# A change to a kernel

A Trainium2 kernel in raw Bass. Each change is traced through the code before it is run; then its result is given, and at the end why.

## The inputs

From the reference program:

~~~python
D_MODEL = 1024
BATCH = 1
SEQ = 256
DEPTH = 4
CHUNK = 64
N_MIXERS = 3
HEAD_DIM = 64
N_HEADS = D_MODEL // HEAD_DIM
FOX_BLOCK = 128
B_LEFT_CHUNKS = 8
REL_CLIP = 128
C_KV_HEADS = N_HEADS // 8
C_GROUP = N_HEADS // C_KV_HEADS
C_WINDOW = 128
C_LEFT_CHUNKS = C_WINDOW // CHUNK - 1
ROPE_THETA = 10000.0
D_FF = 2816
CONV_WIDTH = 3
PLE_DIM = 256
EPS = 1e-6
FORGET_BIAS = 4.0
N_A = (DEPTH + 2) // 3
N_B = (DEPTH + 1) // 3
N_C = DEPTH // 3
kernel_name = "hybrid_streaming_fox_relpos_swa_convffn"
_drawn_inputs = setup_inputs
def setup_inputs(seed: int = 0) -> dict:
    key = jax.random.key(seed)
    ks = jax.random.split(key, 24)
    f32 = jnp.float32
    D = D_MODEL
    nrm = lambda k, shape, s: jax.random.normal(k, shape, f32) * s
    gain = lambda k, shape: 1.0 + 0.05 * jax.random.normal(k, shape, f32)
    c_cols = D + 2 * C_KV_HEADS * HEAD_DIM
    return {
        "x": nrm(ks[0], (BATCH, SEQ, D), 1.0),
        "p": nrm(ks[1], (DEPTH, BATCH, SEQ, PLE_DIM), 1.0),
        "attn_norm": gain(ks[2], (DEPTH, D)),
        "w_in_a": nrm(ks[3], (N_A, D, 3 * D + N_HEADS), D ** -0.5),
        "b_f": FORGET_BIAS + 0.5 * jax.random.normal(ks[4], (N_A, N_HEADS), f32),
        "qn_a": gain(ks[5], (N_A, HEAD_DIM)),
        "kn_a": gain(ks[6], (N_A, HEAD_DIM)),
        "w_in_b": nrm(ks[7], (N_B, D, 3 * D), D ** -0.5),
        "rel_bias": nrm(ks[8], (N_B, 2 * REL_CLIP + 1, N_HEADS), 0.5),
        "qn_b": gain(ks[9], (N_B, HEAD_DIM)),
        "kn_b": gain(ks[10], (N_B, HEAD_DIM)),
        "w_in_c": nrm(ks[11], (N_C, D, c_cols), D ** -0.5),
        "sinks": nrm(ks[12], (N_C, N_HEADS), 0.5),
        "qn_c": gain(ks[13], (N_C, HEAD_DIM)),
        "kn_c": gain(ks[14], (N_C, HEAD_DIM)),
        "w_o": nrm(ks[15], (DEPTH, D, D), D ** -0.5),
        "ffn_norm": gain(ks[16], (DEPTH, D)),
        "w_up": nrm(ks[17], (DEPTH, D, 2 * D_FF), D ** -0.5),
        "conv_w": nrm(ks[18], (DEPTH, CONV_WIDTH, 2 * D_FF), CONV_WIDTH ** -0.5),
        "conv_b": nrm(ks[19], (DEPTH, 2 * D_FF), 0.01),
        "w_down": nrm(ks[20], (DEPTH, D_FF, D), D_FF ** -0.5),
        "ple_norm": gain(ks[21], (DEPTH, D)),
        "w_ple_gate": nrm(ks[22], (DEPTH, D, D), D ** -0.5),
        "w_ple_proj": nrm(ks[23], (DEPTH, PLE_DIM, D), PLE_DIM ** -0.5),
    }
def setup_inputs(seed=0):
    import zlib
    import numpy as np
    out = dict(_drawn_inputs(seed))
    spreads = {}
    factors = {'qn_a': 3.612,
     'kn_a': 4.14,
     'qn_b': 8.0,
     'kn_b': 8.0,
     'sinks': 8.0,
     'qn_c': 8.0,
     'kn_c': 8.0,
     'conv_b': 4.768,
     'ple_norm': 3.917}
    for name, (base, spread) in spreads.items():
        noise = np.random.default_rng([zlib.crc32(name.encode()), seed]).standard_normal(out[name].shape)
        drawn = base * np.exp(spread * noise) if base else spread * noise
        out[name] = __import__('jax').numpy.asarray(drawn.astype(out[name].dtype))
    for name, factor in factors.items():
        out[name] = (out[name] * factor).astype(out[name].dtype)
    return out
~~~

## The kernel

This version passes the check below. Parts that the changes do not touch are left out, as marked.

~~~python
from contextlib import ExitStack
import concourse.bass as bass
from concourse import mybir
import numpy as np
F32 = mybir.dt.float32
F32R = mybir.dt.float32r
ALU = mybir.AluOpType
ACT = mybir.ActivationFunctionType
AX = mybir.AxisListType
P = 128
D = 1024
SEQ = 256
DEPTH = 4
TT = SEQ // P
KC = D // P
HEADS = 16
# ... lines 17 to 23 left out
FOX, REL, SWA = 0, 1, 2
MIXER = [i % 3 for i in range(DEPTH)]
# ... lines 26 to 35 left out
for _m in MIXER:
# ... lines 37 to 51 left out
FIRST_BLOCK = [sum(len(BLOCKS[m]) for m in MIXER[:i]) for i in range(DEPTH)]
ITEMS = {m: [s for s in SEQUENCE[m] if b[s[0]][0] != "v"] for m, b in BLOCKS.items()}
VS = {m: [s for s in SEQUENCE[m] if "v" in b[s[0]][0]] for m, b in BLOCKS.items()}
FIRST_ITEM = [sum(len(ITEMS[m]) for m in MIXER[:i]) for i in range(DEPTH)]
FIRST_V = [sum(len(VS[m]) for m in MIXER[:i]) for i in range(DEPTH)]
# ... lines 57 to 59 left out
PAIRS = HEADS // 2
# ... lines 61 to 66 left out
STEP_ITEMS = {FOX: {1: (6, 7)}, REL: {1: (6, 7)}, SWA: {2: (4,), 3: (5,)}}
RSTD_ORDER = {FOX: range(8), REL: range(8), SWA: (0, 2, 1, 3, 4, 5)}
STEP_O = {FOX: {6: ((0, 0),), 7: ((1, 0),), 8: ((0, 1), (1, 1))},
          SWA: {6: ((0, 0),), 8: ((1, 0), (0, 1)), 9: ((1, 1),), 10: ((2, 0),)}}
STEP_O[REL] = STEP_O[FOX]
O_TAIL = {FOX: ((2, 0), (2, 1), (3, 0), (3, 1)), SWA: ((2, 1), (3, 0), (3, 1))}
O_TAIL[REL] = O_TAIL[FOX]
BEFORE_STEP_V = {FOX: {2: (1,)}, REL: {2: (1,)}, SWA: {}}
# ... lines 75 to 81 stand in the diff
    return len(BLOCKS[m]) - 1
def item_heads(m, block):
    return 2 if BLOCKS[m][block][0] == "kv" else 8
def pieces(m):
    return [(i, g, t) for i in range(2, len(BLOCKS[m])) for g in range(BLOCKS[m][i][2]) for t in range(TT)]
class Chain:
    def __init__(self, engine, sem):
        self.engine, self.sem, self.n = engine, sem, 0
    def inc(self, ins):
        ins.then_inc(self.sem, 1)
        self.n += 1
    def wait(self):
        self.engine.wait_ge(self.sem, self.n)
def over_units(engine, first, count, body, peel=False):
# ... lines 96 to 109 left out
def trunk(nc, weights, x_in, p_in, gains, smalls, gainT_in, bf_in, conv, wf_in, rel_in, ident_in, consts_in, out):
    with ExitStack() as ctx:
        sb = lambda name, shape, dt=F32, c=ctx: c.enter_context(nc.sbuf_tensor(name, shape, dt))
# ... lines 113 to 131 left out
        p_hi = sb("p_hi", [P, 2, SEQ], F32R)
        p_lo = sb("p_lo", [P, 2, SEQ], F32R)
# ... lines 134 to 139 left out
        den = sb("den", [P, 2, HEADS])
        esink = sb("esink", [P, 2, HEADS])
        bf = sb("bf", [HEADS, 2])
        sel = sb("sel", [P, HEADS], F32R)
        cum = sb("cum", [P, SEQ], F32R)
        with ExitStack() as ffn:
            gT_hi = sb("gT_hi", [P, FC, SEQ], F32R, ffn)
            gT_lo = sb("gT_lo", [P, FC, SEQ], F32R, ffn)
# ... lines 148 to 155 stand in the diff
        kT_lo = sb("kT_lo", [P, HEADS // 2, SEQ], F32R)
        v_hi = sb("v_hi", [P, TT, D], F32R)
        v_lo = sb("v_lo", [P, TT, D], F32R)
        pT_hi = sb("pT_hi", [P, 2, 2, 3 * P], F32R)
        pT_lo = sb("pT_lo", [P, 2, 2, 3 * P], F32R)
        qn = sb("qn", [P, 3, 512])
        with ExitStack() as only_fox:
            fz = sb("fz", [HEADS, SEQ], F32, only_fox)
            fe = sb("fe", [HEADS, SEQ], F32, only_fox)
            fmin = sb("fmin", [HEADS, SEQ], F32, only_fox)
        with ExitStack() as only_swa:
            rope_c = sb("rope_c", [P, 512], F32, only_swa)
            rope_s = sb("rope_s", [P, 2, 512], F32, only_swa)
            qr = sb("qr", [P, TT, HEADS], F32, only_swa)
# ... lines 170 to 175 stand in the diff
        sc_tok = tok_row[:, 512:512 + 4 * 3 * P].rearrange("p (b n) -> p b n", b=4)
        sc_gain = gain[:, 0:2 * 3 * P].rearrange("p (b n) -> p b n", b=2)
        def sc(m, h):
            slot = h % SC[m]
            return sc_tok[:, slot, :] if slot < 4 else sc_gain[:, slot - 4, :]
        bank = [ctx.enter_context(nc.psum_tensor(f"bank{i}", [P, 512], F32)) for i in range(8)]
        acc, aux = bank[:4], bank[4:]
# ... lines 183 to 196 left out
        def rstd_count(L, i):
            return FIRST_ITEM[L] + RSTD_ORDER[MIXER[L]].index(i) + 1
# ... lines 199 to 218 left out
        p_landed = sem("p_landed")
# ... lines 220 to 258 left out
        p_ready = sem("p_ready")
        rden_ready = sem("rden_ready")
# ... lines 261 to 270 left out
        esink_ready = sem("esink_ready")
# ... lines 272 to 279 left out
        ps_hi = sem("ps_hi")
        ps_ready = sem("ps_ready")
# ... lines 282 to 294 left out
        def wait_block(engine, L, i, t):
            if t == 0:
                engine.wait_ge(in_done, FIRST_BLOCK[L] + i + 1)
            else:
                engine.wait_ge(unit_used, FIRST_IN[L] + sum(b[2] for b in BLOCKS[MIXER[L]][:i + 1]))
# ... lines 300 to 308 left out
        def item_gain(L, i):
            which = 0 if BLOCKS[MIXER[L]][ITEMS[MIXER[L]][i][0]][0] == "q" else 1
# ... lines 311 to 313 left out
        def _(sp):
# ... lines 315 to 329 left out
            for t in range(TT):
                for b in range(2):
                    c = slice(b * 512, (b + 1) * 512)
# ... lines 333 to 337 left out
        def _(act):
            own = Chain(act, act_own)
            def split_hi(u, slot, half, first=False, halves=(0, 1)):
                for q in halves:
# ... lines 342 to 345 left out
                    nc.scalar.activation(w_hi[:, slot, q * HALF:(q + 1) * HALF], w_raw[:, raw, :], ACT.Copy).then_inc(hi_ready, 1)
            def split_next(u):
                if u + RING < UNITS:
                    split_hi(u + RING, u % RING, half_of(u + RING))
            def split_half(first, j):
                u = first + j // 2 + RING
                split_hi(u, u % RING, half_of(u), halves=(j % 2,))
            def split_looped(u, slot, half, k):
                split_hi(u + RING, slot, lambda q: (half(q)[0], half(q)[1] + 2 * RING // RAW))
            def square(n, t):
                for b in range(2):
                    c = slice(b * 512, (b + 1) * 512)
# ... lines 358 to 364 left out
            def round_hT(n, t):
                for b in range(2):
                    act.wait_ge(tr_done, 4 * n + 2 * t + b + 1)
                    nc.scalar.activation(hT_hi[:, 4 * b:4 * b + 4, t * P:(t + 1) * P],
                                         row_bank(n, t, b)[:, :].rearrange("p (c s) -> p c s", c=4),
                                         ACT.Copy).then_inc(hT_hi_ready, 1)
# ... lines 371 to 375 left out
            def norm(n, units, before=None, between=None):
                units = list(units)
                if before:
                    before(0)
                    split_half(units[0], 0)
                    square(n, 0)
                    split_half(units[0], 1)
# ... lines 383 to 406 left out
            round_hT(0, 1)
            split_hi(3, 3, half_of(3), first=True)
            act.wait_ge(small_landed, 80)
            nc.scalar.activation(wf_hi[:], wf_raw[:], ACT.Copy).then_inc(wf_hi_ready, 1)
            nc.scalar.activation(nsink[:], sink, ACT.Copy, scale=-1.0).then_inc(sink_ready, 1)
            act.wait_ge(consts_landed, 16)
            nc.scalar.activation(sel[:], sel_raw, ACT.Copy).then_inc(sel_ready, 1)
# ... lines 414 to 421 stand in the diff
                        act.wait_ge(qk_tr, n + 1)
                        hi, _, c, k = item_place(m, i)
                        t = ITEMS[m][i][1]
                        nc.scalar.activation(hi[:, c:c + k, t * P:(t + 1) * P],
                                             item_bank(m, i)[:, 0:k * P].rearrange("p (c s) -> p c s", c=k),
                                             ACT.Copy, scale=1.0 if m == SWA else item_gain(L, i)).then_inc(qkT_hi_ready, 1)
                def evacuate_item(i):
# ... lines 429 to 434 left out
                    nc.scalar.activation(qn[:, n % 3, 0:cols], src[:, 0:cols], ACT.Copy).then_inc(raw_ready, 1)
# ... lines 436 to 438 left out
                    if BLOCKS[m][blk][0] == "kv":
                        for twice in range(2):
                            ins = nc.scalar.activation(
                                v_hi[:, t, 0:256].rearrange("p (h c d) -> p h c d", c=2, d=HD)[:, :, twice, :],
                                src[:, P:2 * P].rearrange("p (h d) -> p h d", d=HD), ACT.Copy)
                        ins.then_inc(v_hi_ready, 1)
                def evacuate_v(j):
# ... lines 446 to 448 left out
                    nc.scalar.activation(v_hi[:, t, c * 512:(c + 1) * 512], in_bank(blk, t)[:, :], ACT.Copy).then_inc(v_hi_ready, 1)
                def gate_logs():
                    act.wait_ge(f_z, L // 3 + 1)
                    own.inc(nc.scalar.activation(fe[:], fz[:], ACT.Abs))
                    own.wait()
                    own.inc(nc.scalar.activation(fe[:], fe[:], ACT.Exp, scale=-1.0))
                    own.wait()
                    nc.scalar.activation(fe[:], fe[:], ACT.Ln, bias=1.0).then_inc(f_ln, 1)
                def round_cum():
                    act.wait_ge(cum_sum, L // 3 + 1)
                    act.wait_ge(cum_zero, 1)
                    nc.scalar.activation(cum[HD:HD + HEADS, :], fz[:], ACT.Copy)
                    nc.scalar.activation(cum[0:HEADS, :], fz[:], ACT.Copy).then_inc(cum_hi_ready, 1)
                if L == 0:
                    act.wait_ge(gainT_ready, 3)
                first = FIRST_IN[L]
                evacuate_item(0)
# ... lines 466 to 478 stand in the diff
                    evacuate_item(3)
                    split_next(first + 3)
                    copy_items(0)
                    if m == FOX:
                        gate_logs()
                    copy_items(1)
                    if m == FOX:
                        round_cum()
                    split_next(first + 4)
                    copy_items(2)
# ... lines 489 to 491 left out
                    copy_items(3)
                    split_next(first + 6)
                    evacuate_item(6)
                    copy_items(4)
                    evacuate_item(7)
                    split_next(first + 7)
                    copy_items(5)
                def exps(h):
                    g = HEADS * L + h
                    for qb in range(2):
# ... lines 502 to 506 left out
                        nc.scalar.activation(sc(m, h)[:, c0:c1], sc(m, h)[:, c0:c1], ACT.Exp,
                                             bias=nmax[:, qb, h:h + 1], scale=qr[:, qb, h:h + 1] if m == SWA else -1.0,
                                             accum_out=den[:, qb, h:h + 1]).then_inc(p_ready, 1)
                def sink_exps(pair):
                    act.wait_ge(esum_ready, pair + 1)
                    hs = slice(2 * pair, 2 * pair + 2)
                    nc.scalar.activation(esink[:, :, hs], esink[:, :, hs], ACT.Exp).then_inc(esink_ready, 1)
                def round_pT(h):
# ... lines 515 to 517 left out
                    if PAIRS * L + pair >= 2:
                        act.wait_ge(pv_done, PAIRS * L + pair - 1)
                    nc.scalar.activation(pT_hi[:, pair % 2, h % 2, :], pt_bank(h)[:, 0:3 * P], ACT.Copy).then_inc(pt_hi_ready, 1)
                def round_o(pair):
                    act.wait_ge(pv_done, PAIRS * L + pair + 1)
# ... lines 523 to 526 left out
                    for e in range(2):
                        r = slice(e * HD, (e + 1) * HD)
                        ins = nc.scalar.activation(hT_hi[r, pair, :], value_bank(pair)[r, e * SEQ:(e + 1) * SEQ], ACT.Copy)
                    ins.then_inc(o_hi_ready, 1)
                for s in range(PAIRS + LAG[m] + 2):
                    for j in BEFORE_STEP_V[m].get(s, ()):
                        evacuate_v(j)
                    if m == SWA:
# ... lines 535 to 540 stand in the diff
                            sink_exps(s)
                    if s < PAIRS:
                        exps(2 * s)
                        exps(2 * s + 1)
                    if m != SWA and s >= LAG[m] + 2:
                        round_o(s - LAG[m] - 2)
                    if m == SWA and s == 0:
                        evacuate_item(5)
                    for j in STEP_V[m].get(s, ()):
                        evacuate_v(j)
# ... lines 551 to 559 stand in the diff
                split_next(FIRST_O[L] + 1)
                split_next(FIRST_O[L] + 2)
                square(n1, 0)
                square(n1, 1)
                act.wait_ge(ple_first, L + 1)
                for b in range(2):
                    nc.scalar.activation(pp[:, 0, b * 512:(b + 1) * 512], ple_banks[b][:, :], ACT.Copy).then_inc(pp_first, 1)
                round_hT(n1, 0)
                split_half(FIRST_O[L] + 3, 0)
                round_hT(n1, 1)
                split_half(FIRST_O[L] + 3, 1)
                split_next(FIRST_PLE[L])
                def up_unit(u, slot, half, k):
# ... lines 573 to 585 left out
                    nc.scalar.activation(gT_hi[:, k, :], gate_c[:, b, :], ACT.Copy).then_inc(gT_hi_ready, 1)
# ... lines 587 to 597 left out
        def _(dve):
            own = Chain(dve, dve_own)
            def split_lo(u, slot, half, halves=(0, 1)):
                for q in halves:
                    dve.wait_ge(hi_ready, u * 2 + (q + 1))
                    cols = slice(q * HALF, (q + 1) * HALF)
                    nc.vector.tensor_tensor(w_lo[:, slot, cols], w_raw[:, half(q)[0], :], w_hi[:, slot, cols].bitcast(F32),
                                            ALU.subtract).then_inc(lo_ready, 1)
            def split_next(u):
                if u + RING < UNITS:
                    split_lo(u + RING, u % RING, half_of(u + RING))
            def split_half(first, j):
                u = first + j // 2 + RING
                split_lo(u, u % RING, half_of(u), halves=(j % 2,))
            def split_looped(u, slot, half, k):
                split_lo(u + RING, slot, half)
            def add_tile(n, t):
                for b in range(2):
                    c = slice(b * 512, (b + 1) * 512)
                    wait_tile(dve, n - 1, t, b)
                    nc.vector.tensor_tensor(x[:, t, c], x[:, t, c], row_bank(n, t, b)[:, :], ALU.add).then_inc(x_ready, 1)
            def add_gated(L, t):
                for b in range(2):
                    c = slice(b * 512, (b + 1) * 512)
# ... lines 622 to 625 left out
                    own.inc(nc.vector.tensor_tensor(tok[:, t, c], tok[:, t, c], pp[:, t, c], ALU.mult))
                    own.wait()
                    nc.vector.tensor_tensor(x[:, t, c], x[:, t, c], tok[:, t, c], ALU.add).then_inc(x_ready, 1)
            def normalise(n, t):
# ... lines 630 to 634 left out
                for b in range(2):
                    c = slice(b * 512, (b + 1) * 512)
                    nc.vector.scalar_tensor_tensor(tok[:, t, c], x[:, t, c], rstd[:, t:t + 1], gain[:, c],
                                                   ALU.mult, ALU.mult).then_inc(tok_ready, 1)
            def rest_hT(n, t):
                for b in range(2):
                    dve.wait_ge(hT_hi_ready, 4 * n + 2 * t + b + 1)
                    part = (slice(None), slice(4 * b, 4 * b + 4), slice(t * P, (t + 1) * P))
                    nc.vector.tensor_tensor(hT_lo[part], row_bank(n, t, b)[:, :].rearrange("p (c s) -> p c s", c=4),
                                            hT_hi[part].bitcast(F32), ALU.subtract).then_inc(hT_ready, 1)
            def norm(n, units, add, between=None):
                units = list(units)
                add(0)
                if n % 3 == 0:
                    split_half(units[0], 0)
                    normalise(n, 0)
                    split_half(units[0], 1)
                    split_half(units[1], 0)
                    rest_hT(n, 0)
                    split_half(units[1], 1)
                    add(1)
                    split_next(units[-2])
                else:
# ... lines 658 to 662 left out
                    add(1)
# ... lines 664 to 677 left out
            normalise(0, 1)
            split_lo(1, 1, half_of(1))
            split_lo(2, 2, half_of(2))
            rest_hT(0, 1)
            split_lo(3, 3, half_of(3))
            dve.wait_ge(wf_hi_ready, 1)
            nc.vector.tensor_tensor(wf_lo[:], wf_raw[:], wf_hi[:].bitcast(F32), ALU.subtract).then_inc(wf_ready, 1)
# ... lines 685 to 692 stand in the diff
                    if i >= 4:
                        dve.wait_ge(hrstd_ready, rstd_count(L, i - 4))
                    elif item0:
                        dve.wait_ge(hrstd_ready, item0)
                    nc.vector.reduce_sum(hsum[:, n % 4, 0:cols // HD],
                                         sq[:, 0:cols].rearrange("p (h d) -> p h d", d=HD),
                                         axis=AX.X).then_inc(hsum_ready, 1)
                def turn_item(i):
                    n, cols = item0 + i, item_cols(m, i)
                    blk, t = ITEMS[m][i]
                    heads = cols // HD
                    which = 0 if BLOCKS[m][blk][0] == "q" else 1
                    dve.wait_ge(raw_ready, n + 1)
                    if which:
                        item = qn[:, n % 3, 0:cols].rearrange("p (h d) -> p h d", d=HD)
                        dve.wait_ge(hrstd_ready, rstd_count(L, i))
                        nc.vector.tensor_tensor(item, item, hrstd[:, n % 2, 0:heads].unsqueeze(2).to_broadcast([P, heads, HD]),
                                                ALU.mult).then_inc(qn_scaled, 1)
                        dve.wait_ge(qn_scaled, i // 2 + 1)
                    if i >= 2:
                        dve.wait_ge(qn_ready, n - 1)
                    halves = lambda a: a.rearrange("p (h a d) -> p h a d", a=2, d=HD // 2)
                    src, dst, table = halves(qn[:, n % 3, 0:cols]), halves(rope_s[:, i % 2, 0:cols]), rtab[:, which, 1, t, :]
                    for a in range(2):
                        ins = nc.vector.tensor_tensor(dst[:, :, a, :], src[:, :, 1 - a, :],
                                                      table[:, (1 - a) * HD // 2:(2 - a) * HD // 2].unsqueeze(1)
                                                      .to_broadcast([P, heads, HD // 2]), ALU.mult)
                    ins.then_inc(rope_s_ready, 1)
                def rest_items(*items):
                    for i in items:
                        n = item0 + i
                        dve.wait_ge(qkT_hi_ready, n + 1)
                        hi, lo, c, k = item_place(m, i)
                        t = ITEMS[m][i][1]
                        part = (slice(None), slice(c, c + k), slice(t * P, (t + 1) * P))
                        src = item_bank(m, i)[:, 0:k * P].rearrange("p (c s) -> p c s", c=k)
                        if m == SWA:
                            ins = nc.vector.tensor_tensor(lo[part], src, hi[part].bitcast(F32), ALU.subtract)
                        else:
                            ins = nc.vector.scalar_tensor_tensor(lo[part], src, item_gain(L, i), hi[part].bitcast(F32),
                                                                 ALU.mult, ALU.subtract)
                        ins.then_inc(qkT_ready, 1)
                def rest_v(j):
# ... lines 736 to 739 left out
                    if kind == "v":
                        cols = slice(c * 512, (c + 1) * 512)
                        ins = nc.vector.tensor_tensor(v_lo[:, t, cols], src[:, :], v_hi[:, t, cols].bitcast(F32), ALU.subtract)
                    else:
                        for twice in range(2):
                            at = lambda a: a[:, t, 0:256].rearrange("p (h c d) -> p h c d", c=2, d=HD)[:, :, twice, :]
                            ins = nc.vector.tensor_tensor(at(v_lo), src[:, P:2 * P].rearrange("p (h d) -> p h d", d=HD),
                                                          at(v_hi).bitcast(F32), ALU.subtract)
                    ins.then_inc(v_ready, 1)
                def gate_in():
                    k = L // 3
                    dve.wait_ge(f_done, k + 1)
                    nc.vector.tensor_scalar(fz[:], aux[1][0:HEADS, 0:SEQ], bf[:, k:k + 1], None, ALU.add).then_inc(f_z, 1)
                def gate_sum():
                    k = L // 3
                    own.inc(nc.vector.tensor_scalar(fmin[:], fz[:], 0.0, None, ALU.min))
                    own.wait()
                    dve.wait_ge(f_ln, k + 1)
                    nc.vector.tensor_tensor_scan(fz[:], fmin[:], fe[:], 0.0, ALU.add, ALU.subtract).then_inc(cum_sum, 1)
                def rest_cum():
                    dve.wait_ge(cum_hi_ready, L // 3 + 1)
                    for r in (HD + CUM_LO, CUM_LO):
                        ins = nc.vector.tensor_tensor(cum[r:r + HEADS, :], fz[:], cum[0:HEADS, :].bitcast(F32), ALU.subtract)
                    ins.then_inc(cum_ready, 1)
                first = FIRST_IN[L]
# ... lines 765 to 784 stand in the diff
                    split_next(first)
                    sum_item(2)
                    split_next(first + 1)
                    split_next(first + 2)
                    sum_item(3)
                    split_next(first + 3)
                    rest_items(0)
                    if m == FOX:
                        gate_in()
                    rest_items(1)
# ... lines 795 to 799 left out
                    rest_items(2)
                    sum_item(4)
                    sum_item(5)
                    split_next(first + 5)
                    rest_items(3)
                    split_next(first + 6)
                    sum_item(6)
                    rest_items(4)
                    sum_item(7)
                    split_next(first + 7)
                    rest_items(5)
                def mask_scores(h):
# ... lines 812 to 817 left out
                    for qb in range(2):
                        c0, c1 = (0, P) if qb == 0 else (P, 3 * P)
                        table = rel[:, (h // 2) % 2, h % 2, :] if m == REL else maskF if m == FOX else maskW
                        nc.vector.tensor_tensor_reduce(out=sc(m, h)[:, c0:c1], in0=aux[h % 2][:, qb * SEQ:qb * SEQ + c1 - c0],
                                                       in1=table[:, P * (1 - qb):SEQ], scale=-1.0 if m == REL else 1.0,
                                                       scalar=-3.0e38 if m == SWA else 3.0e38, op0=ALU.add,
                                                       op1=ALU.max if m == SWA else ALU.min,
                                                       accum_out=nmax[:, qb, h:h + 1]).then_inc(s_min, 1)
                def sink_sums(pair):
                    hs = slice(2 * pair, 2 * pair + 2)
                    dve.wait_ge(s_min, 2 * (HEADS * L + 2 * pair + 2))
                    dve.wait_ge(hrstd_ready, item0 + (4 if pair < 4 else 6))
                    own.inc(nc.vector.tensor_tensor(nmax[:, :, hs], nmax[:, :, hs], qr[:, :, hs], ALU.mult))
                    own.wait()
                    nc.vector.scalar_tensor_tensor(nmax[:, :, hs], nmax[:, :, hs], -1.0,
                                                   nsink[:, hs].unsqueeze(1).to_broadcast([P, 2, 2]),
                                                   ALU.mult, ALU.min).then_inc(max_ready, 1)
                    dve.wait_ge(max_ready, pair + 1)
                    nc.vector.tensor_tensor(esink[:, :, hs], nmax[:, :, hs], sink[:, hs].unsqueeze(1).to_broadcast([P, 2, 2]),
# ... lines 837 to 847 stand in the diff
                    nc.vector.tensor_tensor(pT_lo[:, pair % 2, h % 2, :], pt_bank(h)[:, 0:3 * P],
                                            pT_hi[:, pair % 2, h % 2, :].bitcast(F32), ALU.subtract).then_inc(pt_ready, 1)
                def rest_o(pair):
                    dve.wait_ge(o_hi_ready, PAIRS * L + pair + 1)
                    for e in range(2):
                        r = slice(e * HD, (e + 1) * HD)
                        ins = nc.vector.tensor_tensor(hT_lo[r, pair, :], value_bank(pair)[r, e * SEQ:(e + 1) * SEQ],
                                                      hT_hi[r, pair, :].bitcast(F32), ALU.subtract)
# ... lines 856 to 858 left out
                for s in range(PAIRS + LAG[m] + 2):
                    for j in BEFORE_STEP_V[m].get(s, ()):
                        rest_v(j)
                    if s < PAIRS:
                        mask_scores(2 * s)
                        mask_scores(2 * s + 1)
                        if m == SWA:
                            sink_sums(s)
                    if m == SWA:
# ... lines 868 to 879 stand in the diff
                        for j in STEP_SPLITS[m].get(s - 1, ()):
                            split_half(first, j)
                    else:
                        if s >= LAG[m] + 2:
                            rest_o(s - LAG[m] - 2)
                        for j in STEP_V[m].get(s, ()):
                            rest_v(j)
# ... lines 887 to 897 stand in the diff
                split_half(FIRST_O[L] + 2, 0)
                add_tile(n1, 0)
                split_half(FIRST_O[L] + 2, 1)
                add_tile(n1, 1)
                normalise(n1, 0)
                normalise(n1, 1)
                rest_hT(n1, 0)
                split_half(FIRST_O[L] + 3, 0)
                rest_hT(n1, 1)
                split_half(FIRST_O[L] + 3, 1)
# ... lines 908 to 911 left out
                def up_unit(u, slot, half, k):
# ... lines 913 to 915 left out
                    for tap in (1, 0):
                        lag = 2 - tap
                        for side, buf in ((0, gate_c), (1, up_c)):
                            if tap == 0:
                                dve.wait_ge(conv_tap, k * 2 + (2 * FC * L + side + 1))
                            ins = nc.vector.scalar_tensor_tensor(
                                buf[:, b, lag:SEQ], up_bank(L, slot)[:, side * SEQ:side * SEQ + SEQ - lag],
                                c[:, 4 * side + tap:4 * side + tap + 1], buf[:, b, lag:SEQ], ALU.mult, ALU.add)
# ... lines 924 to 936 left out
        def _(pool):
            own = Chain(pool, pool_own)
# ... lines 939 to 943 left out
            def rsqrt(dst, src, width, done):
                own.inc(nc.gpsimd.tensor_scalar(src, src, EPS, None, ALU.add))
                own.wait()
                nc.gpsimd.tensor_tensor(dst, src, neghalf[:, 0:width], ALU.pow).then_inc(done, 1)
            def norm_rstd(n):
                for t in range(TT):
                    pool.wait_ge(ssq_ready, 2 * n + t + 1)
                    own.inc(nc.gpsimd.tensor_tensor(ssq[:, t, 0:1], ssq[:, t, 0:1], ssq[:, t, 1:2], ALU.add))
                    own.wait()
                    rsqrt(rstd[:, t:t + 1], ssq[:, t, 0:1], 1, rstd_ready)
            own.inc(nc.gpsimd.memset(neghalf[:], -0.5))
            own.wait()
            pool.dma_start(small[:], bass.AP(smalls.tensor, 0, [[0, P], [1, S_END]])).then_inc(small_landed, 16)
            pool.dma_start(gainT[:], gainT_in).then_inc(small_landed, 16)
            norm_rstd(0)
            pool.dma_start(p_raw[:], p_in[0]).then_inc(p_landed, 16)
            pool.dma_start(wf_raw[:], wf_in).then_inc(small_landed, 16)
            pool.dma_start(bf[:], bf_in).then_inc(small_landed, 16)
            pool.dma_start(consts[:], consts_in).then_inc(consts_landed, 16)
            pool.dma_start(conv_sb[:], conv).then_inc(small_landed, 16)
            nc.gpsimd.memset(cum[:].bitcast(F32), 0.0).then_inc(cum_zero, 1)
            pool.wait_ge(small_landed, 80)
            for L in range(DEPTH):
                if MIXER[L] != SWA:
                    nc.gpsimd.tensor_scalar(gainT[:, L, 0:1], gainT[:, L, 0:1], HD ** -0.5 if MIXER[L] == REL else -(HD ** -0.5),
                                            None, ALU.mult).then_inc(gainT_ready, 1)
            own.inc(nc.gpsimd.tensor_scalar(hgain[:, :, 0, :], hgain[:, :, 0, :], HD ** -0.5, None, ALU.mult))
            own.wait()
            for L in range(DEPTH):
                m = MIXER[L]
                item0 = FIRST_ITEM[L]
                if L:
                    pool.wait_ge(unit_used, FIRST_GATE[L - 1])
                    pool.dma_start(p_raw[:], p_in[L]).then_inc(p_landed, 16)
                    norm_rstd(3 * L)
                    pool.wait_ge(x_ready, 12 * L)
                if m != SWA:
                    load_gain(3 * L + 1)
                if m == REL:
                    load_bias(0)
                    load_bias(1)
                if m == SWA:
                    for which in range(2):
                        for table, a in ((cos.unsqueeze(2).to_broadcast([P, TT, 2, HD // 2]), 0), (sin, 1)):
                            own.inc(nc.gpsimd.tensor_tensor(
# ... lines 989 to 992 left out
                    own.wait()
                def item_rstd(i):
                    n, heads = item0 + i, item_heads(m, ITEMS[m][i][0])
                    blk, t = ITEMS[m][i]
                    kind, c, _ = BLOCKS[m][blk]
                    pool.wait_ge(hsum_ready, n + 1)
                    into = qr[:, t, 8 * c:8 * c + 8] if m == SWA and kind == "q" else hrstd[:, n % 2, 0:heads]
                    rsqrt(into, hsum[:, n % 4, 0:heads], heads, hrstd_ready)
# ... lines 1001 to 1007 left out
                def turn_item(i):
                    n, heads = item0 + i, item_heads(m, ITEMS[m][i][0])
                    blk, t = ITEMS[m][i]
                    which = 0 if BLOCKS[m][blk][0] == "q" else 1
                    cols = heads * HD
                    pool.wait_ge(raw_ready, n + 1)
                    if which:
                        pool.wait_ge(qn_scaled, i // 2 + 1)
                    own.inc(nc.gpsimd.tensor_tensor(rope_c[:, 0:cols].rearrange("p (h d) -> p h d", d=HD),
                                                    qn[:, n % 3, 0:cols].rearrange("p (h d) -> p h d", d=HD),
                                                    rtab[:, which, 0, t, :].unsqueeze(1).to_broadcast([P, heads, HD]), ALU.mult))
                    own.wait()
                    pool.wait_ge(rope_s_ready, i + 1)
                    copies = item_place(m, i)[3] * P // cols
                    part = lambda a: a.rearrange("p (h d) -> p h d", d=HD).unsqueeze(2).to_broadcast([P, heads, copies, HD])
                    nc.gpsimd.tensor_tensor(qn[:, n % 3, 0:copies * cols].rearrange("p (h c d) -> p h c d", c=copies, d=HD),
                                            part(rope_c[:, 0:cols]), part(rope_s[:, i % 2, 0:cols]), ALU.add).then_inc(qn_ready, 1)
                    pool.wait_ge(qn_ready, n + 1)
                def prepare_bias(pair):
                    pool.wait_ge(rel_landed[pair % 2], 16 * (pair // 2 + 1))
                    r = rel[:, pair % 2, :, SEQ - CHUNK:SEQ]
                    nc.gpsimd.tensor_tensor(r, r, maskB.unsqueeze(1).to_broadcast([P, 2, CHUNK]), ALU.add).then_inc(bias_ready, 1)
                def normalise_p(h):
                    pool.wait_ge(rden_ready, HEADS * L + h + 1)
                    for c, qb in ((slice(0, P), 0), (slice(P, 3 * P), 1)):
                        nc.gpsimd.tensor_scalar(sc(m, h)[:, c], sc(m, h)[:, c], den[:, qb, h:h + 1], 1.0,
                                                ALU.mult, ALU.mult).then_inc(pn_ready, 1)
                if m == SWA:
                    item_rstd(0)
                    turn_item(0)
                    turn_item(1)
                    item_rstd(2)
                    turn_item(2)
                    turn_item(3)
                    item_rstd(1)
                    item_rstd(3)
                else:
                    for i in range(len(ITEMS[m])):
                        if i == 6 and m == REL:
                            prepare_bias(0)
                            prepare_bias(1)
                        item_rstd(i)
                        scale_item(i)
                for s in range(PAIRS):
                    if m == REL and s + 2 < PAIRS:
                        pool.wait_ge(s_min, 2 * (HEADS * L + 2 * s + 2))
# ... lines 1054 to 1065 stand in the diff
                norm_rstd(3 * L + 1)
                load_gain(3 * L + 2)
                def up_unit(u, slot, half, k):
                    b = slot % 2
                    pool.wait_ge(silu_done, k + (FC * L + 1))
                    nc.gpsimd.tensor_tensor(gate_c[:, b, :], gate_c[:, b, :], up_c[:, b, :], ALU.mult).then_inc(prod_done, 1)
                    pool.wait_ge(gT_hi_ready, k + (FC * L + 1))
                    nc.gpsimd.tensor_tensor(gT_lo[:, k, :], gate_c[:, b, :], gT_hi[:, k, :].bitcast(F32), ALU.subtract).then_inc(gT_ready, 1)
# ... lines 1074 to 1078 left out
        def _(pe):
# ... lines 1080 to 1091 left out
            def rows_unit(first, k, count, t, left_hi, left_lo, banks, chunks=(0, 1)):
                slot = (first + k) % RING
                ts = slice(t * P, (t + 1) * P)
# ... lines 1095 to 1105 left out
            def last_rows_unit(first, k, count, t, left_hi, left_lo, banks):
                slot = (first + k) % RING
                ts = slice(t * P, (t + 1) * P)
# ... lines 1109 to 1128 left out
            for L in range(DEPTH):
                m = MIXER[L]
                item0 = FIRST_ITEM[L]
                n0 = 3 * L
                def in_unit(i, g, u, t):
# ... lines 1134 to 1136 left out
                    ts = slice(t * P, (t + 1) * P)
                    for c in range(chunks):
                        k = chunks * g + c
                        col = slice(c * width, (c + 1) * width)
# ... lines 1141 to 1204 left out
                for j in range(EARLY_PIECES[m]):
                    piece(j)
                    transpose_items(*ITEMS_AFTER_PIECE[m].get(j, ()))
# ... lines 1208 to 1210 left out
                def score_pair(pair):
# ... lines 1212 to 1219 left out
                    halves = [slice(0, HD), slice(HD, P)]
                    for qb in range(2):
                        keys = P if qb == 0 else SEQ
                        cols = slice(qb * SEQ, qb * SEQ + keys)
                        ts = slice(qb * P, (qb + 1) * P)
# ... lines 1225 to 1249 left out
                def values(pair):
# ... lines 1251 to 1255 left out
                    else:
                        pe.wait_ge(o_ready, PAIRS * L + pair - 1)
                    vc = (pair // 4 if m == SWA else pair) * P
                    both = value_bank(pair)[:, :].rearrange("p (e s) -> p e s", e=2)
                    for kc, ps, dst in ((0, slice(0, SEQ), both), (1, slice(SEQ, 3 * P), both[:, :, P:SEQ])):
# ... lines 1261 to 1263 left out
                def o_piece(k, t):
# ... lines 1265 to 1272 left out
                    pe.wait_ge(o_ready, PAIRS * L + 2 * k + 2)
# ... lines 1274 to 1279 left out
                for s in range(PAIRS + LAG[m] + 1):
                    if s < PAIRS:
                        score_pair(s)
                    if m != SWA:
                        for j in STEP_PIECES[m].get(s, ()):
                            piece(j)
                        for k, t in STEP_O[m].get(s, ()):
                            o_piece(k, t)
                    if LAG[m] <= s < PAIRS + LAG[m]:
                        transpose_p(2 * (s - LAG[m]))
                        transpose_p(2 * (s - LAG[m]) + 1)
                    transpose_items(*STEP_ITEMS[m].get(s, ()))
                    if s > LAG[m]:
                        values(s - LAG[m] - 1)
                    if m == SWA:
                        for j in STEP_PIECES[m].get(s, ()):
                            piece(j)
                        for k, t in STEP_O[m].get(s, ()):
# ... lines 1298 to 1301 left out
                pe.wait_ge(ps_ready, L + 1)
                rows_unit(FIRST_PLE[L], 0, 1, 0, p_hi, p_lo, ple_banks).then_inc(ple_first, 1)
                transpose_tok(n0 + 1, 0)
                rows_unit(FIRST_PLE[L], 0, 1, 1, p_hi, p_lo, ple_banks, chunks=(0,))
                transpose_tok(n0 + 1, 1)
                rows_unit(FIRST_PLE[L], 0, 1, 1, p_hi, p_lo, ple_banks, chunks=(1,)).then_inc(unit_used, 1)
                pe.wait_ge(pp_first, 2 * (L + 1))
                def up_unit(u, slot, half, k):
# ... lines 1310 to 1312 left out
                    for side in range(2):
                        for c in range(KC):
                            if side == 0 and c in (0, KC // 2):
                                pe.wait_ge(hT_ready, 4 * (n0 + 1) + (3 if c == 0 else 4))
                            col = slice(c * 256 + side * P, c * 256 + (side + 1) * P)
# ... lines 1318 to 1379 left out
def kernel(**inputs):
# ... lines 1381 to 1384 left out
    for L, m in enumerate(MIXER):
# ... lines 1386 to 1390 left out
    heads = [np.stack([a[f"qn_{'abc'[m]}"][L // 3], a[f"kn_{'abc'[m]}"][L // 3]]) for L, m in enumerate(MIXER)]
# ... lines 1392 to 1394 left out
    arrays = {
        "weights": np.stack(units).reshape(UNITS, P, 2, HALF).transpose(0, 2, 1, 3).reshape(2 * UNITS, P, HALF),
        "x_in": a["x"][0],
        "p_in": a["p"][:, 0].reshape(DEPTH, SEQ, 2, P).transpose(0, 3, 2, 1),
# ... lines 1399 to 1415 left out
~~~

## The check

Each version is built for the chip and then run in the instruction-level simulator with its race detector on. The run must end, and the outputs must be finite and agree with the reference within bounds. A version can fail by a data race, a semaphore race, a deadlock, NaN or inf, wrong values, a read of memory that it has not written, or a refusal by the build. The simulator fills memory that was never written with NaN and refuses most reads of bytes that still belong to an earlier tile.

## Change 1, to the kernel above

~~~diff
--- before.py
+++ after.py
@@ -75,7 +75,7 @@
 STEP_V = {FOX: {1: (0,), 4: (2,), 5: (3,)}, SWA: {}}
 STEP_V[REL] = STEP_V[FOX]
 STEP_SPLITS = {FOX: {1: (16,), 2: (17, 18), 3: (19,), 4: (20,), 5: (21,), 6: (22,), 7: (23,)},
-               SWA: {1: (8,), 2: (9,)}}
+               SWA: {3: (4,), 4: (5,), 5: (6,), 6: (7,), 7: (8,), 8: (9,)}}
 STEP_SPLITS[REL] = STEP_SPLITS[FOX]
 LAST_UNIT = [u for L in range(DEPTH) for u in (FIRST_PLE[L] - 1, FIRST_GATE[L] - 1, FIRST_GATE[L] + ROW_UNITS - 1)]
 def last_block(m):
@@ -148,8 +148,6 @@
             gate_c = sb("gate_c", [P, 2, SEQ], F32, ffn)
             up_c = sb("up_c", [P, 2, SEQ], F32, ffn)
             pp = sb("pp", [P, TT, D], F32, ffn)
-        with ExitStack() as early:
-            p_raw = sb("p_raw", [P, 2, SEQ], F32, early)
         qT_hi = sb("qT_hi", [P, HEADS // 2, SEQ], F32R)
         qT_lo = sb("qT_lo", [P, HEADS // 2, SEQ], F32R)
         kT_hi = sb("kT_hi", [P, HEADS // 2, SEQ], F32R)
@@ -170,6 +168,7 @@
             rtab = sb("rtab", [P, 2, 2, TT, HD], F32, only_swa)
         with ExitStack() as only_rel:
             rel = sb("rel", [P, 2, 2, SEQ], F32, only_rel)
+        p_raw = sb("p_raw", [P, 2, SEQ])
         tok_row = tok[:].rearrange("p t d -> p (t d)")
         SC = {FOX: 4, REL: 4, SWA: 6}
         sq = tok_row[:, 0:512]
@@ -414,8 +413,6 @@
             for L in range(DEPTH):
                 m = MIXER[L]
                 item0, v0 = FIRST_ITEM[L], FIRST_V[L]
-                act.wait_ge(p_landed, 16 * (L + 1))
-                nc.scalar.activation(p_hi[:], p_raw[:], ACT.Copy).then_inc(ps_hi, 1)
                 def copy_items(*items):
                     for i in items:
                         n = item0 + i
@@ -466,13 +463,15 @@
                 evacuate_item(1)
                 split_next(first)
                 evacuate_item(2)
-                split_next(first + 1)
                 if m == SWA:
                     evacuate_item(3)
-                    copy_items(0)
-                    split_next(first + 2)
-                    copy_items(1, 2, 3)
-                    split_next(first + 3)
+                    copy_items(0, 1)
+                    split_next(first + 1)
+                    copy_items(2)
+                else:
+                    split_next(first + 1)
+                if m == SWA:
+                    copy_items(3)
                     evacuate_item(4)
                 else:
                     split_next(first + 2)
@@ -535,6 +534,7 @@
                         if LAG[m] <= s < PAIRS + LAG[m]:
                             round_pT(2 * (s - LAG[m]))
                             round_pT(2 * (s - LAG[m]) + 1)
+                        copy_items(*STEP_ITEMS[m].get(s, ()))
                         if s >= LAG[m] + 2:
                             round_o(s - LAG[m] - 2)
                         if s < PAIRS:
@@ -551,9 +551,13 @@
                     if m != SWA and LAG[m] <= s < PAIRS + LAG[m]:
                         round_pT(2 * (s - LAG[m]))
                         round_pT(2 * (s - LAG[m]) + 1)
-                    copy_items(*STEP_ITEMS[m].get(s, ()))
+                    if m != SWA:
+                        copy_items(*STEP_ITEMS[m].get(s, ()))
                     for j in STEP_SPLITS[m].get(s, ()):
                         split_half(first, j)
+                    if s == PAIRS:
+                        act.wait_ge(p_landed, 16 * (L + 1))
+                        nc.scalar.activation(p_hi[:], p_raw[:], ACT.Copy).then_inc(ps_hi, 1)
                     if s == PAIRS + 1:
                         split_next(FIRST_O[L])
                 n1 = 3 * L + 1
@@ -685,8 +689,6 @@
             for L in range(DEPTH):
                 m = MIXER[L]
                 item0, v0 = FIRST_ITEM[L], FIRST_V[L]
-                dve.wait_ge(ps_hi, L + 1)
-                nc.vector.tensor_tensor(p_lo[:], p_raw[:], p_hi[:].bitcast(F32), ALU.subtract).then_inc(ps_ready, 1)
                 def sum_item(i):
                     n, cols = item0 + i, item_cols(m, i)
                     dve.wait_ge(sq_ready, n + 1)
@@ -765,20 +767,19 @@
                 if m == SWA:
                     sum_item(0)
                     rest_v(0)
+                    sum_item(1)
                     turn_item(0)
-                    sum_item(1)
                     turn_item(1)
-                    split_next(first)
+                    split_half(first, 0)
                     sum_item(2)
                     rest_v(1)
+                    split_half(first, 1)
                     turn_item(2)
-                    split_next(first + 1)
                     sum_item(3)
                     turn_item(3)
-                    rest_items(0)
-                    split_next(first + 2)
-                    rest_items(1, 2, 3)
-                    split_next(first + 3)
+                    rest_items(0, 1)
+                    split_next(first + 1)
+                    rest_items(2, 3)
                 else:
                     sum_item(0)
                     sum_item(1)
@@ -837,11 +838,14 @@
                                             ALU.add).then_inc(esum_ready, 1)
                 def invert_sums(h):
                     dve.wait_ge(p_ready, 2 * (HEADS * L + h + 1))
-                    if m == SWA:
-                        dve.wait_ge(esink_ready, h // 2 + 1)
-                        own.inc(nc.vector.tensor_tensor(den[:, :, h:h + 1], den[:, :, h:h + 1], esink[:, :, h:h + 1], ALU.add))
-                        own.wait()
                     nc.vector.reciprocal(den[:, :, h:h + 1], den[:, :, h:h + 1]).then_inc(rden_ready, 1)
+                def invert_with_sinks(pair):
+                    hs = slice(2 * pair, 2 * pair + 2)
+                    dve.wait_ge(p_ready, 2 * (HEADS * L + 2 * pair + 2))
+                    dve.wait_ge(esink_ready, pair + 1)
+                    own.inc(nc.vector.tensor_tensor(den[:, :, hs], den[:, :, hs], esink[:, :, hs], ALU.add))
+                    own.wait()
+                    nc.vector.reciprocal(den[:, :, hs], den[:, :, hs]).then_inc(rden_ready, 2)
                 def rest_pT(h):
                     pair = h // 2
                     dve.wait_ge(pt_hi_ready, HEADS * L + h + 1)
@@ -868,12 +872,15 @@
                         if LAG[m] <= s < PAIRS + LAG[m]:
                             rest_pT(2 * (s - LAG[m]))
                             rest_pT(2 * (s - LAG[m]) + 1)
+                        rest_items(*STEP_ITEMS[m].get(s, ()))
+                        if 1 <= s <= PAIRS:
+                            invert_with_sinks(s - 1)
                         if s >= LAG[m] + 2:
                             rest_o(s - LAG[m] - 2)
                     else:
                         for j in STEP_SPLITS[m].get(s - 1, ()):
                             split_half(first, j)
-                    if s < PAIRS:
+                    if m != SWA and s < PAIRS:
                         invert_sums(2 * s)
                         invert_sums(2 * s + 1)
                     if m == SWA:
@@ -887,11 +894,14 @@
                         if LAG[m] <= s < PAIRS + LAG[m]:
                             rest_pT(2 * (s - LAG[m]))
                             rest_pT(2 * (s - LAG[m]) + 1)
-                    rest_items(*STEP_ITEMS[m].get(s, ()))
+                    if m != SWA:
+                        rest_items(*STEP_ITEMS[m].get(s, ()))
                     if m == SWA and s < 2:
                         sum_item(4 + s)
                         turn_item(4 + s)
                     if s == PAIRS + 1:
+                        dve.wait_ge(ps_hi, L + 1)
+                        nc.vector.tensor_tensor(p_lo[:], p_raw[:], p_hi[:].bitcast(F32), ALU.subtract).then_inc(ps_ready, 1)
                         split_next(FIRST_O[L])
                 n1 = 3 * L + 1
                 split_next(FIRST_O[L] + 1)
@@ -1054,12 +1064,12 @@
                         load_bias(s + 2)
                     if m == REL and s and s + 1 < PAIRS:
                         prepare_bias(s + 1)
+                    if m == SWA and s < 2:
+                        turn_item(4 + s)
                     normalise_p(2 * s)
                     normalise_p(2 * s + 1)
                     if m == SWA and s < 2:
-                        turn_item(4 + s)
-                    if m == SWA and 1 <= s < 3:
-                        item_rstd(3 + s)
+                        item_rstd(4 + s)
                 if m == SWA:
                     pool.wait_ge(pt_done, HEADS * L + 12)
                     load_gain(3 * L + 1)
~~~

### Trace

1. The diff, hunk by hunk:
- `STEP_SPLITS[SWA]` becomes steps 3..8 with half indices 4..9.
- `p_raw` leaves the `early` scope before `qT_hi` and is allocated from `ctx` after `only_rel` closes.
- ACT drops the layer-head wait on `p_landed` and the `p_hi` write with `ps_hi`.
- ACT's SWA prologue is reordered: items 0..3, with `split_next(first + 1)` as the last whole split.
- ACT's SWA steps move `copy_items`. The `p_hi` rounding goes to `s == PAIRS`.
- DVE drops the layer-head `p_lo`. Its SWA prologue is reordered.
- `invert_with_sinks(pair)` replaces two `invert_sums` in SWA, with `rden_ready` raised by 2.
- DVE steps call it at s = 1..8. `p_lo` goes to `s == PAIRS + 1`.
- Pool runs `turn_item(4 + s)` before `normalise_p`, and `item_rstd(4 + s)` after it for s < 2.

2. SWA splits. `split_half(first, j)` uses unit `first + j // 2 + RING`. The prologue covers `first` and `first + 1`. Halves 4..9 cover `first + 2`, `+3` and `+4`, both halves each. ACT runs j=4 at s=3 and j=9 at s=8. DVE reads `STEP_SPLITS[m].get(s - 1)`, so it runs them at s=4..9. The loop length is `PAIRS + LAG[m] + 2`, at least 10 for any non-negative LAG, so s=9 exists. DVE's `split_half(first, 0)` and `(first, 1)` together equal the old `split_next(first)`. No unit is lost, and hi and lo are produced in the same ascending order.

3. Where does `p_raw` now lie? `sb` enters each tensor in the stack given as `c`, and closing a scope deallocates its tensors. Offsets in bytes per partition from the end of the closed `ffn` scope's base:
- `qT_hi`, `qT_lo`, `kT_hi`, `kT_lo`: 4 × 8192 = 32768.
- `v_hi`, `v_lo`: 2 × 8192, giving 49152.
- `pT_hi`, `pT_lo`: 2 × 6144, giving 61440.
- `qn`: 3 × 512 × 4 = 6144, giving 67584.

`only_fox` starts at 67584: `fz` 67584..68607, `fe` 68608..69631, `fmin` next. It closes, so `only_swa` starts at 67584 too, with `rope_c` at 67584..69631. `only_rel` puts `rel` at 67584..71679. It closes as well, and only then comes `p_raw = sb("p_raw", [P, 2, SEQ])`, 2048 bytes, at 67584..69631.

So `p_raw` shares bytes with `fz` and `fe` on partitions 0..15, with all of `rope_c`, and with `rel[:, 0]`. The default `ctx` protects it from later allocations only; the three scopes already handed out those addresses.

4. Does space suffer? `p_raw` needs 2048 bytes where `only_swa` already reached 2048 + 4096 + 128 + 2048 = 8320. The peak does not grow.

5. Is the sharing ordered in layer 0 (FOX)? Pool issues `pool.dma_start(p_raw[:], p_in[0]).then_inc(p_landed, 16)`. `p_landed` marks its completion. The removed ACT line `act.wait_ge(p_landed, 16 * (L + 1))` stood before every item of the layer. The replacement stands at `s == PAIRS`, after the whole prologue.

DVE writes `fz` in `gate_in`: `dve.wait_ge(f_done, k + 1)`, then `tensor_scalar(fz[:], ...)`. Its printed predecessors go through `wf_hi_ready`, where ACT waited `small_landed` 80, which counts five other DMAs. Could the later DMAs on the pool queue prove that `p_raw` landed? The Trainium skill's DMA page says of HWDGE that completion is not FIFO per issuing engine, and that a later k = 1 DMA's full semaphore says nothing about an earlier k = 16 DMA's other 15 engines. No wait on `p_landed` orders the DMA's write of `p_raw[0:16, 0, :]` with DVE's write of `fz`. No wait on `p_landed` stands between the DMA's write of `p_raw[0:16, 1, :]` and ACT's `fe` write either.

6. Even with a prompt DMA, layer 0's values are lost. `fz` is written by `gate_in` and again by the scan, and `fe` by ACT three times. At s = 8 ACT reads `p_raw` into `p_hi`, so 16 partitions hold gate sums instead of `p`. DVE's `p_lo` subtraction then restores those same wrong values. Those are finite and wrong.

7. Layer 1 (REL). Pool issues `p_raw` from `p_in[1]`, then after `norm_rstd` and `x_ready` it calls `load_bias(0)`, which by its name and `rel_landed[0]` fills `rel[:, 0]`. Its body is left out. `prepare_bias(0)` visibly waits `rel_landed[0]` and rewrites `rel[:, 0, :, 192:256]` without any `p_landed` wait. Those are `p_raw` bytes again. In layer 2 Pool's `turn_item` writes `rope_c` over the full 2048 bytes.

8. Was the old placement safe, so that the removed blocks mattered? Old `p_raw` sat at `qT_hi`'s start. ACT consumed it at the layer head before its own `qT_hi` copies, and `p_landed` was waited there. The move drops precisely that protection and reaches a different set of aliases.

9. Pool SWA order. At s=0 `turn_item(4)` needs `raw_ready` and `rope_s_ready` 5. ACT's item 4 is evacuated in the prologue, and DVE calls `turn_item(4)` at the end of s=0. Then `normalise_p(0)` needs `rden_ready` 1 above the base, from DVE's `invert_with_sinks(0)` at s=1. DVE at s=1 first runs `sink_sums(1)`, needing `hrstd_ready` `item0 + 4`, given by Pool before the loop. `item_rstd(4)` follows and no printed wait closes a cycle. `sink_sums(4)` needs `item0 + 6`, reached after Pool's s=1.

10. `invert_with_sinks`. `rden_ready` rises by 2 for a pair, so head `2*pair` waits on an odd value that the same increment meets. Eight calls give 16 = HEADS, keeping later bases. `own.wait()` separates the add from the reciprocal.

11. Weighing. The reordering in SWA shows no fault in the printed lines. The relocation of `p_raw` likely gives two faults: the pair of writes in layer 0, which no wait on `p_landed` orders, and the corrupted `p` values seen only near the layer's end. The race comes first, at `gate_in` of layer 0. The forecast is a data race between the `p_raw` DMA and the FOX scratch writes.

Verdict before the run: it fails with a data race (chance of passing: 4 in 100).

### Result

The version read memory that it had not written, or went out of bounds.

~~~text
RuntimeError: Attempt to read data for sbuf tensor p_raw (id: 59) accessed memory that's potentially conflicting with
  - fz (line 112, 
~~~

## Trying a fix

Steps 3 and 6 found it: the refused read is of `p_raw` (id 59), and `fz` is the named owner; the message is cut after "line 112,". `p_raw` needs bytes clear of all three scopes. `p_lo`, idle until its subtraction, supplies them without extra space.

~~~diff
--- before.py
+++ after.py
@@ -169,5 +169,5 @@
         with ExitStack() as only_rel:
             rel = sb("rel", [P, 2, 2, SEQ], F32, only_rel)
-        p_raw = sb("p_raw", [P, 2, SEQ])
+        p_raw = p_lo[:].bitcast(F32)
         tok_row = tok[:].rearrange("p t d -> p (t d)")
         SC = {FOX: 4, REL: 4, SWA: 6}
~~~

The DMA now fills `p_lo`; ACT rounds it into `p_hi`, and after `ps_hi` DVE subtracts in place, element by element. The wait on `unit_used` at `FIRST_GATE[L - 1]` puts the next load after the matmuls that read `p_lo`. No space is added. The build might object to an unrounded DMA write beneath an F32R operand, though `cum` already takes an F32 memset. The reordered SWA waits could still hide a second fault. Chance of passing: 77 in 100.

The patched version was refused by the build.

~~~text
DOES NOT COMPILE: [INTERNAL_ERROR] [NCC_INLA001] Unhandled exception with message: === BIR verification failed ===
Reason: Instruction output is consumed by FP32r matmult I-7497 but is not rounded to FP32r
Instruction: I-5737
Opcode: DMACopy
Instruction Source: (DMACopy: I-5737)Source Kernel "kernel:"File "kernel.py",line 969
Output index: 0
Argument AP:
Access Pattern: [[512,128],[1,512]]
Offset: 0
Memory Location: {p_lo}@SB<0,149120>(128x2048)#Internal DebugInfo: <p_lo||[128, 2, 256]>
[cut]
~~~

### A second try, on top of the first

The first patch fell short: it put the DMA's unrounded bytes in `p_lo`, and the build names the DMACopy output at `p_lo` as consumed by an FP32r matmult. The later rounding by DVE does not exempt it; the message is cut at the library frames. `p_raw` needs to be its own F32 tensor. The message puts `p_lo` at 149120; its 2048 bytes, 1352 for `den` to `cum`, and the 75904 up to the end of `rtab` reach at least 228424, so 2048 more would pass 229376. Behind `rel`, offsets 71680 to 73728 lie above `fz`, `fe`, `fmin` and equal `rope_s[:, 1]`. In SWA the load must therefore follow `turn_item(5)`, the last reader there.

~~~diff
--- before.py
+++ after.py
@@ -169,5 +169,5 @@
         with ExitStack() as only_rel:
             rel = sb("rel", [P, 2, 2, SEQ], F32, only_rel)
-        p_raw = p_lo[:].bitcast(F32)
+            p_raw = sb("p_raw", [P, 2, SEQ], F32, only_rel)
         tok_row = tok[:].rearrange("p t d -> p (t d)")
         SC = {FOX: 4, REL: 4, SWA: 6}
@@ -985,5 +985,6 @@
                 if L:
                     pool.wait_ge(unit_used, FIRST_GATE[L - 1])
-                    pool.dma_start(p_raw[:], p_in[L]).then_inc(p_landed, 16)
+                    if m != SWA:
+                        pool.dma_start(p_raw[:], p_in[L]).then_inc(p_landed, 16)
                     norm_rstd(3 * L)
                     pool.wait_ge(x_ready, 12 * L)
@@ -1067,4 +1068,6 @@
                     if m == SWA and s < 2:
                         turn_item(4 + s)
+                    if m == SWA and s == 1:
+                        pool.dma_start(p_raw[:], p_in[L]).then_inc(p_landed, 16)
                     normalise_p(2 * s)
                     normalise_p(2 * s + 1)
~~~

FOX and REL scratch end below `p_raw`. In SWA, Pool waits for `rope_s_ready` and then for its own `qn_ready` before the load, and ACT waits for `p_landed` only at `s == PAIRS`. Each layer still adds 16, and the scope's end at 73728 stays below the 75904 of `only_swa`. The remaining risks are a byte layout altered by padding, and an SWA wait or hazard in left-out lines that the earlier failures hid. Chance of passing: 84 in 100.

The patched version passed the check.

The run confirms that `p_raw` behind `rel`, with the SWA load after `turn_item(5)`, passes the check; the patched version was not run on a chip. The patch cures the fault. It gives up the load at the head of the SWA layer. The first try's "bytes clear of all three scopes" asks too much: the patched `p_raw` still shares `rope_s[:, 1]`. No run tested the late load alone.

## Why change 1 failed

The deciding rule is in the check's text: most reads of bytes that still belong to another tensor are refused. Before the change both reads of `p_raw` stood at the layer head, behind `p_landed` and `ps_hi`, and its bytes were those of `qT_hi`, which ACT wrote only afterwards. A chip would be harmed too: where the load lands before `fz` and `fe` are written, gate data would be split into `p_hi` and `p_lo` on 16 partitions (not run).

The trace in hindsight. Steps 3 and 6 hold the real cause. The ranking in step 11 failed. It said "The race comes first, at `gate_in` of layer 0", assuming that the detector stops on the two writes of step 5.

Step 6 closed with "Those are finite and wrong", though the check states that it refuses most reads of bytes still owned by an earlier tile. That rule turns step 6 into a stop wherever the DMA lands before `fz` is written, as step 6 supposes, while the race needed an absence of ordering that the printed lines cannot fully establish.

The run reported no race before this read. The patched version has none of the overlaps of steps 5, 6 and 7. The bytes that it shares with `rope_s` are loaded in SWA only once their last reader is done.

To carry over. When an SBUF tensor is moved below closed allocation scopes, or its read is moved later, list the byte ranges of every scope that used that base. If a write by another tensor falls between its fill and its read, and waits order all three, forecast the checker's refusal of the read before wrong values.
